# Forward pass of a hybrid convolution, attention, expert-routing and MLP stack

A Trainium2 kernel in Tile, and a series of changes to it. Each change is traced through the code, then its result is given.

The activations stay transposed in SBUF as `xT`, eight blocks of 128 features by 256 tokens, and the stages `even`, `peer`, `odd`, `peer`, `mix2` and `mlp` run in turn, with projections added back by `residual`. Every weight block listed in `STREAM` is loaded by `Stream` into one of three `w_raw` slots and split into `w_hi` and `w_lo`, so that `mm3` recovers precision with three matmuls. In `even`, two sets of generators are interleaved with the projections: `flow` advances one step per `flow.step()`, and `bg` emits Vector work such as the convolution taps as far as a credit in nanoseconds allows. Accumulators sit in PSUM under the tags `pj`, `pa` and `acc0` to `acc3`. The code order under `manual_schedule`, tracked reads and writes, and the slot counts of each tag order the work.

## The inputs

The reference program's inputs, by name, type and shape:

~~~text
x: float32 [1, 256, 1024]
ev_norm_mix: float32 [1, 1024]
ev_w_in: float32 [1, 1024, 2576]
ev_conv_w: float32 [1, 31, 512]
ev_conv_b: float32 [1, 512]
ev_conv_ln_g: float32 [1, 512]
ev_conv_ln_b: float32 [1, 512]
ev_gate_w2: float32 [1, 16, 256]
ev_gate_b: float32 [1, 256]
ev_gla_norm_g: float32 [1, 128]
ev_w_out: float32 [1, 1024, 1024]
od_norm_mix: float32 [1, 1024]
od_w_in: float32 [1, 1024, 3088]
od_fgate_b: float32 [1, 16]
od_q_norm_g: float32 [1, 64]
od_k_norm_g: float32 [1, 64]
od_w_out: float32 [1, 1024, 1024]
ffn_norm: float32 [2, 1024]
peer_wq: float32 [2, 1024, 2048]
peer_keys: float32 [2, 8, 2, 128, 128]
peer_u: float32 [2, 16384, 1024]
peer_v: float32 [2, 16384, 1024]
mix_norm_2: float32 [1, 1024]
w_in_2: float32 [1, 1024, 3840]
q_norm_2: float32 [1, 64]
k_norm_2: float32 [1, 64]
sinks_2: float32 [1, 8]
sgu_norm_2: float32 [1, 512]
w_s_2: float32 [1, 8, 128, 128]
b_s_2: float32 [1, 8, 128]
w_oa_2: float32 [1, 512, 1024]
w_ob_2: float32 [1, 512, 1024]
w_out_2: float32 [1, 1024, 1024]
ffn_norm_2: float32 [1, 1024]
w_up_2: float32 [1, 1024, 5632]
conv_w_2: float32 [1, 3, 5632]
conv_b_2: float32 [1, 5632]
w_down_2: float32 [1, 2816, 1024]
~~~

## The kernel

This version passes the check below. Parts that the changes do not touch are left out, as marked.

~~~python
from collections import deque
from contextlib import ExitStack
import numpy as np
import concourse.bass as bass
import concourse.tile as tile
from concourse import mybir
from concourse._compat import with_exitstack
F32 = mybir.dt.float32
F32R = mybir.dt.float32r
BF16 = mybir.dt.bfloat16
I32 = mybir.dt.int32
U32 = mybir.dt.uint32
AF = mybir.ActivationFunctionType
OP = mybir.AluOpType
AX = mybir.AxisListType
PSUM = bass.MemoryType.PSUM
P = 128
S = 256
D = 1024
KD = 8
EPS = 1e-6
NEG = -1e30
NFF = 22
NUP = 44
CONVW = 31
NCAND = 50
NCH = 128
LEVELS = (32, 16, 8, 4, 2, 1)
ACT_HOT = 3
G_COST = 1500
E_SLACK = 1500
CONV_PE = 8
U_SLACK = 1500
def _cols(v):
    return np.asarray(v).reshape(-1, P).T
def _blk_t(w):
    c = w.shape[1] // P
    return w.reshape(KD, P, c, P).transpose(2, 1, 0, 3).reshape(c, P, KD * P)
def _layout_cols():
    names = [("ev_norm", 8), ("od_norm", 8), ("ffn0", 8), ("ffn1", 8), ("mix2", 8), ("ffn2", 8),
             ("convw", 4 * CONVW), ("convb", 4), ("lng", 4), ("lnb", 4), ("glag", 1),
             ("odq", 1), ("odk", 1), ("q2", 1), ("k2", 1), ("sinks", 8),
             ("cw2", 3 * NUP), ("cb2", NUP), ("fgb", 16)]
    off, at = {}, 0
    for n, w in names:
        off[n] = (at, w)
        at += w
    return off, at
COLS, NCOLS = _layout_cols()
def _head_perm():
    order = []
    for i in range(4):
        for h in (i, i + 4):
            order.extend(range(h * 64, (h + 1) * 64))
    return np.array(order)
def _constants():
    i = np.arange(P)
    ident = np.eye(P, dtype=np.float32)
    ones = np.ones((P, P), np.float32)
    bd64 = (i[:, None] // 64 == i[None, :] // 64).astype(np.float32)
    upper = (i[:, None] <= i[None, :]).astype(np.float32)
    tri64 = upper * bd64 / 16.0
    iota = np.broadcast_to(i.astype(np.float32), (P, P))
    causal = np.where(i[:, None] >= i[None, :], 0.0, NEG).astype(np.float32)
    lm = []
    for half in LEVELS:
        blk = i // (2 * half)
        second = (i // half) % 2
        lm.append(((blk[:, None] == blk[None, :]) & (second[:, None] == 0) & (second[None, :] == 1)))
    lm.append(i[:, None] == i[None, :])
    lmask = np.stack(lm, 1).astype(np.float32).reshape(P, 7 * P)
    qi = i[:, None]
    kj = np.arange(2 * P)[None, :]
    dist = qi + P - kj
    valid = (dist >= 0) & (dist < P)
    slopes = np.exp2(-8.0 * (np.arange(8, dtype=np.float32) + 1.0) / 8)
    alibi = np.where(valid[:, None, :], -slopes[None, :, None] * dist[:, None, :].astype(np.float32), NEG)
    sel = np.zeros((P, 16, P), np.float32)
    for h in range(16):
        sel[h, h, :] = 1.0
    return {
        "c_base": np.concatenate([ident, ones, bd64, upper, tri64, iota, causal], 1).astype(np.float32),
        "c_lmask": lmask,
        "c_alibi": alibi.astype(np.float32).reshape(P, 8 * 2 * P),
        "c_sel": sel[:16].reshape(16, 16 * P),
    }
def _pairs():
    out = []
    for a in range(16):
        for b in range(16):
            if (a + 1) * (b + 1) <= 16:
                out.append((a, b))
    return out
# ... lines 94 to 98 left out
    def rep(a, n):
        return np.broadcast_to(np.asarray(a).reshape(1, -1), (P, n))
# ... lines 101 to 150 left out
STREAM = [("s_even", 28), ("s_wq0", 16), ("s_u0", NCH), ("s_v0", NCH), ("s_odd", 32), ("s_wq1", 16),
          ("s_u1", NCH), ("s_v1", NCH), ("s_mix2", 46), ("s_up", NUP), ("s_down", NFF)]
class Background:
    def __init__(self):
        self.q = deque()
        self.credit = 0.0
    def add(self, gen):
        self.q.append(gen)
    def _one(self):
        try:
            return next(self.q[0])
        except StopIteration:
            self.q.popleft()
            return 0.0
    def run(self, ns):
        if not self.q:
            self.credit = 0.0
            return
        self.credit += ns
        while self.q and self.credit > 0:
            self.credit -= self._one()
    def drain(self):
        while self.q:
            self._one()
        self.credit = 0.0
class Flow:
    def __init__(self):
        self.active = []
    def add(self, gen):
        self.active.append(gen)
    def step(self):
        self.active = [g for g in self.active if next(g, self) is not self]
    def drain(self):
        while self.active:
            self.step()
class Stream:
    def __init__(self, nc, pool, aps, raw, parts, look):
        self.nc, self.pool, self.aps = nc, pool, aps
        self.raw_n, self.parts_n, self.look = raw, parts, look
        self.raws, self.split = deque(), deque()
        self.i_dma = self.i_split = self.i_use = 0
        self.n = len(aps)
    def _dma(self):
        t = self.pool.tile([P, D], F32, tag="w_raw", name="w_raw", bufs=self.raw_n)
        self.nc.sync.dma_start(t, self.aps[self.i_dma])
        self.raws.append(t)
        self.i_dma += 1
    def _split(self):
        nc = self.nc
        while self.i_dma < min(self.n, self.i_split + self.raw_n):
            self._dma()
        raw = self.raws.popleft()
        hi = self.pool.tile([P, D], F32R, tag="w_hi", name="w_hi", bufs=self.parts_n)
        lo = self.pool.tile([P, D], F32R, tag="w_lo", name="w_lo", bufs=self.parts_n)
        nc.scalar.activation(hi, raw, AF.Copy)
        nc.vector.tensor_sub(lo, raw, hi.bitcast(F32))
        self.split.append((hi, lo))
        self.i_split += 1
    def prime(self):
        while self.i_split < min(self.n, self.i_use + self.look):
            self._split()
    def get(self):
        self.i_use += 1
        while self.i_split < min(self.n, self.i_use + self.look):
            self._split()
        return self.split.popleft()
@with_exitstack
def body(ctx: ExitStack, tc: tile.TileContext, a, out, phases=(0, 6)):
    nc = tc.nc
    ctx.enter_context(tc.manual_schedule())
    base = ctx.enter_context(tc.tile_pool(name="base", bufs=1))
    ring = ctx.enter_context(tc.tile_pool(name="ring", bufs=1))
    psum = ctx.enter_context(tc.tile_pool(name="psum", bufs=1, space=PSUM))
    def pj(name="pj"):
        return psum.tile([P, 512], F32, tag="pj", name=name, bufs=2)
    def pa(name="pa"):
        return psum.tile([P, 512], F32, tag="pa", name=name, bufs=2)
    def acc(i, name="acc"):
        return psum.tile([P, 512], F32, tag=f"acc{i}", name=f"{name}{i}")
    xT = base.tile([P, KD, S], F32, name="xT")
    cols = base.tile([P, NCOLS], F32, name="cols")
    cb = base.tile([P, 7 * P], F32, name="cb")
    epst = base.tile([P, 1], F32, name="epst")
    nc.sync.dma_start(xT, a["xT"])
    nc.gpsimd.dma_start(cb, a["c_base"])
    nc.gpsimd.dma_start(cols, a["colp"])
    scr = base.tile([P, 1], F32, name="scr")
    nc.vector.memset(epst, EPS)
    ident, ones, bd64, upper, tri64, iota, causal = [cb[:, i * P:(i + 1) * P] for i in range(7)]
    def col(name, i=0, n=1):
        at, w = COLS[name]
        assert i + n <= w
        return cols[:, at + i:at + i + n]
    aps = []
    for name, n in STREAM:
        for i in range(n):
            aps.append(a[name][i])
    st = Stream(nc, ring, aps, raw=3, parts=3, look=2)
    bg = Background()
    flow = Flow()
    def mm(o, l, r, start, stop):
        nc.tensor.matmul(o, l, r, start=start, stop=stop, skip_group_check=True)
    def mm3(o, l, r, start, stop):
        mm(o, l[0], r[0], start, False)
        mm(o, l[0], r[1], False, False)
        mm(o, l[1], r[0], False, stop)
    def split_to(hi, lo, src):
        nc.scalar.activation(hi, src, AF.Copy)
        nc.vector.tensor_sub(lo, src, hi.bitcast(F32))
    def new_h(pool):
        return (pool.tile([P, KD, S], F32R, name="h_hi", tag="h_hi"),
                pool.tile([P, KD, S], F32R, name="h_lo", tag="h_lo"))
    def preload(func):
        nc.scalar.activation(scr, epst, func)
    def bcast_rows(o, src):
        nc.tensor.transpose(o, src.to_broadcast([P, P]), ident)
    def norm_h(pool, gain, room=None):
        h = new_h(pool)
        if room is None:
            room = pool.tile([P, 4, S], F32, name="n_room")
        ps = pa("n_ps")
        for k in range(KD):
            sq = room[:, k % 2]
            nc.scalar.activation(sq, xT[:, k], AF.Square)
            for tb in range(2):
                mm(ps[:, tb:tb + 1], sq[:, tb * P:(tb + 1) * P], ones[:, 0:1], k == 0 and tb == 0, k == KD - 1)
        rs = base.tile([P, 2], F32, name="n_rs", tag="n_rs")
        nc.scalar.activation(rs, ps[:, 0:2], AF.Sqrt, bias=epst, scale=1.0 / D)
        nc.vector.reciprocal(rs, rs)
        rb = pa("n_rb")
        for tb in range(2):
            bcast_rows(rb[:, tb * P:(tb + 1) * P], rs[:, tb:tb + 1])
        for k in range(KD):
            t = room[:, 2 + k % 2]
            nc.vector.scalar_tensor_tensor(t, xT[:, k], col(gain, k), rb[:, :S], op0=OP.mult, op1=OP.mult)
            split_to(h[0][:, k], h[1][:, k], t)
        return h
    def proj_t(h, o, ks=tuple(range(KD)), w=None, w_off=0):
        if w is None:
            w = st.get()
        for k in ks:
            wk = [t[:, w_off + k * P:w_off + (k + 1) * P] for t in w]
            mm3(o, wk, [t[:, k] for t in h], k == ks[0], k == ks[-1])
    def out_proj(y, ks=tuple(range(KD))):
        for n in range(KD):
            ps = pj("wo")
            proj_t(y, ps[:, :S], ks)
            residual(n, ps[:, :S])
            if n == KD - 3:
                preload(AF.Sqrt)
    def proj_small(h, w, o, m):
        for k in range(KD):
            wk = [t[:, k * m:(k + 1) * m] for t in w]
            mm3(o, wk, [t[:, k] for t in h], k == 0, k == KD - 1)
    def residual(n, ps):
        nc.vector.tensor_add(xT[:, n], xT[:, n], ps)
    def even():
        with ExitStack() as es:
            sp = es.enter_context(tc.tile_pool(name="ev", bufs=1))
            tp = es.enter_context(tc.tile_pool(name="ev_t", bufs=2))
            gw = sp.tile([P, KD * 16], F32, name="glrw")
            gw2 = sp.tile([17, S], F32, name="gw2")
            lmask = sp.tile([P, 7, P], F32, name="lmask")
            nc.gpsimd.dma_start(gw, a["glrw"])
            nc.gpsimd.dma_start(gw2, a["gw2"])
            nc.gpsimd.dma_start(lmask, a["c_lmask"].rearrange("p (l t) -> p l t", l=7))
            h = norm_h(sp, "ev_norm")
            f2 = lambda t: t.rearrange("p a b -> p (a b)")
            y = (sp.tile([P, KD, S], F32R, name="y_hi"), sp.tile([P, KD, S], F32R, name="y_lo"))
            ub = sp.tile([P, 4, 30 + S], F32, name="ub")
            yc = sp.tile([P, 4, S], F32, name="yc")
            nc.vector.memset(ub[:, :, 0:30], 0.0)
            kT = sp.tile([P, 2, S], F32, name="kT")
            qT = sp.tile([P, 2, S], F32, name="qT")
            bT = sp.tile([P, 2, S], F32, name="bT")
            vn = sp.tile([P, 2, 512], F32, name="vn")
            sr = sp.tile([P, 4, S], F32, name="sr")
            eb = sp.tile([P, 2, S], F32, name="eb")
            qe = sp.tile([P, 2, S], F32, name="qe")
            kd = sp.tile([P, 2, S], F32, name="kd")
            kdn = sp.tile([P, 2, S], F32, name="kdn")
            stt = sp.tile([P, 2, 3, P], F32, name="state")
            zs = [sp.tile([P, 2, S], F32, name=f"z{half}") for half in LEVELS]
            def decays():
                gws = (sp.tile([P, KD * 16], F32R, name="gws_h"), sp.tile([P, KD * 16], F32R, name="gws_l"))
                split_to(gws[0], gws[1], gw)
                yield
                glr = sp.tile([17, S], F32, name="glr")
                nc.vector.memset(glr, 1.0)
                ps = pa("glr_ps")
                proj_small(h, gws, ps[:16, :S], 16)
                yield
                nc.scalar.activation(glr[:16], ps[:16, :S], AF.Copy)
                yield
                la = sp.tile([P, 2, S], F32, name="la")
                ps = pa("z_ps")
                for tb in range(2):
                    mm(ps[:, tb * S:(tb + 1) * S], glr[:, tb * P:(tb + 1) * P], gw2, tb == 0, tb == 1)
                yield
                zab = tp.tile([P, 512], F32, name="zab", tag="t512")
                nc.scalar.activation(zab, ps, AF.Abs)
                nc.scalar.activation(zab, zab, AF.Exp, scale=-1.0)
                nc.scalar.activation(zab, zab, AF.Ln, bias=1.0)
                nc.vector.scalar_tensor_tensor(f2(la), ps, 0.0, zab, op0=OP.min, op1=OP.subtract)
                yield
                ps = pa("b_ps")
                for p in range(2):
                    for tb in range(2):
                        mm(ps[:, p * S + tb * P:p * S + (tb + 1) * P], la[:, tb, p * P:(p + 1) * P], tri64,
                           p + tb == 0, p + tb == 2)
                yield
                nc.vector.tensor_copy(f2(bT), ps)
                yield
            def conv(c):
                for j in range(CONV_PE, CONVW):
                    nc.vector.scalar_tensor_tensor(yc[:, c], ub[:, c, j:j + S], col("convw", c * CONVW + j),
                                                   yc[:, c], op0=OP.mult, op1=OP.add)
                    yield 400
            def conv_pe(c, pe):
                for j in range(CONV_PE):
                    dg = tp.tile([P, P], F32, name="dg", tag="dg", bufs=4)
                    nc.scalar.activation(dg, ident, AF.Copy, scale=col("convw", c * CONVW + j))
                    mm(pe, dg, ub[:, c, j:j + S], j == 0 and c % 2 == 0, j == CONV_PE - 1)
                    if j % 2:
                        yield
                nc.vector.tensor_scalar(yc[:, c], pe, col("convb", c), None, op0=OP.add)
                bg.add(conv(c))
            flow.add(decays())
            pe = [acc(2, "pe"), acc(3, "pe")]
            for c in range(4):
                pv = pj("aval")
                proj_t(h, pv[:, :S])
                flow.step()
                bg.run(E_SLACK)
                pg = pj("agate")
                proj_t(h, pg[:, :S])
                sg = tp.tile([P, S], F32, name="sg", tag="t256")
                nc.scalar.activation(sg, pg[:, :S], AF.Sigmoid)
                nc.vector.tensor_mul(ub[:, c, 30:], pv[:, :S], sg)
                flow.add(conv_pe(c, pe[c // 2][:, (c % 2) * S:(c % 2 + 1) * S]))
                flow.step()
                bg.run(E_SLACK)
            for t, scale in ((kT, 1.0), (qT, 0.125)):
                for p in range(2):
                    ps = pj("kq")
                    proj_t(h, ps[:, :S])
                    nc.scalar.activation(t[:, p], ps[:, :S], AF.Copy, scale=scale)
                    flow.step()
                    bg.run(E_SLACK)
            flow.drain()
            def levels():
                nc.scalar.activation(f2(eb), f2(bT), AF.Exp)
                b4 = f2(bT).rearrange("p (c t) -> p c t", t=64)
                nc.vector.tensor_sub(f2(kd).rearrange("p (c t) -> p c t", t=64),
                                     b4[:, :, 63:64].to_broadcast([P, 8, 64]), b4)
                nc.scalar.activation(f2(kd), f2(kd), AF.Exp)
                nc.vector.tensor_mul(f2(qe), f2(qT), f2(eb))
                nc.vector.tensor_mul(f2(kd), f2(kd), f2(kT))
                yield
                ps = pa("kd_ps")
                for tb in range(2):
                    for p in range(2):
                        nc.tensor.transpose(ps[:, tb * S + p * P:tb * S + (p + 1) * P],
                                            kd[:, p, tb * P:(tb + 1) * P], ident)
                nc.scalar.activation(f2(kdn), ps, AF.Copy)
                v4 = lambda t, half: f2(t).rearrange("p (b s t) -> p b s t", s=2, t=half)
                for half, z in zip(LEVELS, zs):
                    nb = 512 // (2 * half)
                    bb = f2(bT).rearrange("p (b t) -> p b t", t=2 * half)
                    nc.vector.tensor_sub(f2(z).rearrange("p (b t) -> p b t", t=2 * half), bb,
                                         bb[:, :, half - 1:half].to_broadcast([P, nb, 2 * half]))
                    zz = v4(z, half)
                    nc.scalar.activation(zz[:, :, 0], zz[:, :, 0], AF.Exp, scale=-1.0)
                    nc.scalar.activation(zz[:, :, 1], zz[:, :, 1], AF.Exp)
                    if half in (16, 4):
                        yield
                yield
                for half, z in zip(LEVELS, zs):
                    zz = v4(z, half)
                    nc.vector.tensor_mul(zz[:, :, 0], zz[:, :, 0], v4(kT, half)[:, :, 0])
                    nc.vector.tensor_mul(zz[:, :, 1], zz[:, :, 1], v4(qT, half)[:, :, 1])
                    if half in (16, 4):
                        yield
            flow.add(levels())
            va = [acc(0, "va"), acc(1, "va")]
            for j in range(4):
                w = st.get()
                for kk in range(2):
                    k = 2 * j + kk
# ... lines 440 to 444 left out
            for tb in range(2):
                nc.scalar.activation(vn[:, tb], va[tb], AF.Copy)
            flow.drain()
            def states():
                for c in range(3):
# ... lines 450 to 457 left out
                    for p in range(2):
                        if c == 0:
                            nc.vector.tensor_copy(stt[:, p, 0], ps[:, p * P:(p + 1) * P])
                        else:
                            nc.vector.scalar_tensor_tensor(stt[:, p, c], stt[:, p, c - 1],
                                                           eb[:, p, c * 64 + 63:c * 64 + 64],
                                                           ps[:, p * P:(p + 1) * P], op0=OP.mult, op1=OP.add)
                    yield
            zl = [(z, z) for z in zs] + [(kT, qT)]
            oT = [acc(0, "oT"), acc(1, "oT")]
            started = set()
            def inner(hd, tb):
                p, e = divmod(hd, 2)
                pr = slice(e * 64, (e + 1) * 64)
                ts = slice(tb * P, (tb + 1) * P)
                pm = [pj("pm"), pa("pm")] if tb else [acc(2, "pm"), acc(3, "pm")]
                for l, (za, zb) in enumerate(zl):
                    mm(pm[l // 4][:, (l % 4) * P:(l % 4 + 1) * P], za[pr, p, ts], zb[pr, p, ts],
                       l % 4 == 0, True)
                yield
                sm = tp.tile([P, 7, P], F32, name="sm", tag="sm", bufs=3)
                nc.vector.tensor_mul(f2(sm[:, :4]), pm[0], f2(lmask[:, :4]))
                nc.vector.tensor_mul(f2(sm[:, 4:]), pm[1][:, :3 * P], f2(lmask[:, 4:]))
                yield
                for l in range(7):
                    mm(oT[p][:, e * S + tb * P:e * S + (tb + 1) * P], vn[:, tb, hd * P:(hd + 1) * P], sm[:, l],
                       p not in started, l == 6)
                    started.add(p)
                for c in (2 * tb, 2 * tb + 1):
                    if c > 0:
                        mm(oT[p][:, e * S + c * 64:e * S + (c + 1) * 64], stt[pr, p, c - 1],
                           qe[pr, p, c * 64:(c + 1) * 64], False, True)
                yield
            flow.add(states())
            for hd in range(4):
                ps = pj("r")
                proj_t(h, ps[:, :S])
                nc.scalar.activation(sr[:, hd], ps[:, :S], AF.Silu)
                flow.step()
                bg.run(E_SLACK / 2)
                for tb in range(2):
                    flow.add(inner(hd, tb))
                    flow.step()
                    bg.run(E_SLACK / 2)
            preload(AF.Sqrt)
            flow.drain()
            ps = pa("o_ps")
            for p in range(2):
                sq = tp.tile([P, 512], F32, name="osq", tag="t512")
                nc.scalar.activation(sq, oT[p], AF.Square)
                for i in range(4):
                    mm(ps[:, 4 * p + i:4 * p + i + 1], sq[:, i * P:(i + 1) * P], ones[:, 0:1], p + i == 0, True)
            rs = tp.tile([P, 8], F32, name="ors", tag="ors")
            nc.scalar.activation(rs, ps[:, 0:8], AF.Sqrt, bias=epst, scale=1.0 / P)
            nc.vector.reciprocal(rs, rs)
            bg.run(3000)
            for p in range(2):
                rb = acc(2 + p, "rb")
                for i in range(4):
                    bcast_rows(rb[:, i * P:(i + 1) * P], rs[:, 4 * p + i:4 * p + i + 1])
                g = f2(sr[:, 2 * p:2 * p + 2])
                nc.vector.tensor_mul(g, g, rb)
                t = tp.tile([P, 512], F32, name="oy", tag="t512")
                nc.vector.scalar_tensor_tensor(t, oT[p], col("glag"), g, op0=OP.mult, op1=OP.mult)
                split_to(f2(y[0][:, 4 + 2 * p:6 + 2 * p]), f2(y[1][:, 4 + 2 * p:6 + 2 * p]), t)
            bg.drain()
            st2 = tp.tile([P, 4], F32, name="cst", tag="cst")
            ps = pa("mu_ps")
            for c in range(4):
                for tb in range(2):
                    mm(ps[:, tb:tb + 1], yc[:, c, tb * P:(tb + 1) * P], ones[:, 0:1], c + tb == 0, c == 3)
            nc.vector.tensor_scalar(st2[:, 0:2], ps[:, 0:2], 1.0 / 512, None, op0=OP.mult)
            mb = pa("mu_b")
            for tb in range(2):
                bcast_rows(mb[:, tb * P:(tb + 1) * P], st2[:, tb:tb + 1])
            sq = sp.tile([P, 4, S], F32, name="csq")
            ps = pa("var_ps")
            for c in range(4):
                nc.vector.tensor_sub(yc[:, c], yc[:, c], mb[:, :S])
                nc.scalar.activation(sq[:, c], yc[:, c], AF.Square)
                for tb in range(2):
                    mm(ps[:, tb:tb + 1], sq[:, c, tb * P:(tb + 1) * P], ones[:, 0:1], c + tb == 0, c == 3)
            nc.scalar.activation(st2[:, 2:4], ps[:, 0:2], AF.Sqrt, bias=epst, scale=1.0 / 512)
            preload(AF.Silu)
            nc.vector.reciprocal(st2[:, 2:4], st2[:, 2:4])
            rb = pa("rs_b")
            for tb in range(2):
                bcast_rows(rb[:, tb * P:(tb + 1) * P], st2[:, 2 + tb:3 + tb])
            for c in range(4):
                nc.vector.tensor_mul(yc[:, c], yc[:, c], rb[:, :S])
                nc.scalar.activation(sq[:, c], yc[:, c], AF.Silu, scale=col("lng", c), bias=col("lnb", c))
                split_to(y[0][:, c], y[1][:, c], sq[:, c])
            out_proj(y, (4, 5, 6, 7, 0, 1, 2, 3))
    def peer(l):
        with ExitStack() as es:
            sp = es.enter_context(tc.tile_pool(name=f"pe{l}", bufs=1))
            tp = es.enter_context(tc.tile_pool(name=f"pe_t{l}", bufs=2))
            X = sp.tile([P, NCH, S], F32, name="X")
            NT = 12
            tail = X.rearrange("p c t -> p (c t)")
            cur = [NCH * S]
            def carve(n):
                cur[0] -= n
                return tail[:, cur[0]:cur[0] + n]
# ... lines 562 to 576 left out
            e1 = carve(256)
            e2 = carve(256)
            gsum = carve(16)
            eqt = [carve(16 * NCAND).rearrange("p (r n) -> p r n", n=NCAND) for _ in range(2)]
            first_temp = cur[0] // S
            nc.gpsimd.dma_start(keys, a[f"keys{l}"])
            h = norm_h(sp, f"ffn{l}", room=X[:, 0:4])
            routed = sp.tile([P, 4, S], F32, name="routed")
            e1T, ne1T, e2T, gT = [routed[:, i] for i in range(4)]
            def topk(b, tb):
                e, hd = b % 2, b // 2
                s, s2 = sc[:, b, tb], sc2[tb]
                vv, ii = v16[:, tb, e, hd], iu[:, tb, e, hd]
                nc.vector.max(vv[:, 0:8], s)
                nc.vector.match_replace(s2, vv[:, 0:8], s, -3.0e38)
                nc.vector.max(vv[:, 8:16], s2)
                yield 600
                nc.vector.max_index(ii[:, 0:8], vv[:, 0:8], s)
                nc.vector.max_index(ii[:, 8:16], vv[:, 8:16], s2)
                yield 400
            def route():
                nc.vector.tensor_copy(i16.rearrange("p t e h r -> p (t e h r)"),
                                      iu.rearrange("p t e h r -> p (t e h r)"))
                nc.vector.tensor_scalar(i16[:, :, 0].rearrange("p t h r -> p t (h r)"),
                                        i16[:, :, 0].rearrange("p t h r -> p t (h r)"), 128.0, None, op0=OP.mult)
                yield 600
                for src, dst in ((v16, cand), (i16, pay)):
                    for tb in range(2):
# ... lines 605 to 617 left out
                        assert at + 8 == NCAND
                        yield 1200
                for g in range(16):
                    c2 = cand2[g % 2]
# ... lines 622 to 625 left out
                    nc.vector.max_index(pu[:, g, 8:16], gv[:, g, 8:16], c2)
                    yield 650
                nc.vector.tensor_copy(pf, pu)
                for g in range(16):
                    eq = eqt[g % 2]
                    nc.vector.tensor_tensor(eq, iota[:, 0:NCAND].unsqueeze(1).to_broadcast([P, 16, NCAND]),
                                            pf[:, g].unsqueeze(2).to_broadcast([P, 16, NCAND]), op=OP.is_equal)
                    nc.vector.tensor_tensor(eq, eq, pay[:, g].unsqueeze(1).to_broadcast([P, 16, NCAND]), op=OP.mult)
                    nc.vector.tensor_reduce(ef[:, g], eq, axis=AX.X, op=OP.add)
                    yield 2700
# ... lines 636 to 657 left out
            GT = 4
            def gates():
                def onehots(t0):
                    o1 = tp.tile([P, GT, P], F32, name="o1", tag="o1")
                    o2 = tp.tile([P, GT, P], F32, name="o2", tag="o2")
# ... lines 663 to 674 left out
                def products(o1, o2):
                    g = pa("g")
                    for i in range(GT):
                        mm(g[:, i * P:(i + 1) * P], o1[:, i], o2[:, i], i == 0, i == GT - 1)
                    return g
                def put(t0, g):
                    gt = g.rearrange("p (t c) -> p c t", t=GT)
                    c = done["c"]
                    if c > 0:
                        nc.vector.tensor_mul(X[:, 0:c, t0:t0 + GT], gt[:, 0:c], X[:, 0:c, t0:t0 + GT])
                    if c < NCH:
                        nc.vector.tensor_copy(X[:, c:NCH, t0:t0 + GT], gt[:, c:NCH])
                    done["t"] = t0 + GT
# ... lines 688 to 697 left out
            def score(b):
                ps = pa("sc_ps")
                for tb in range(2):
                    mm(ps[:, tb * P:(tb + 1) * P], qT[:, b, tb * P:(tb + 1) * P], keys[:, b * P:(b + 1) * P],
                       tb == 0, tb == 1)
                nc.scalar.activation(sc[:, b].rearrange("p t n -> p (t n)"), ps[:, :S], AF.Copy)
                for tb in range(2):
                    bg.add(topk(b, tb))
# ... lines 706 to 715 left out
            for c in range(NCH):
# ... lines 717 to 724 left out
                if td > 0:
                    gl = tp.tile([P, S], F32, name="gl", tag="gl")
# ... lines 727 to 732 left out
            def wsplit(c):
                j = c % KD
                wh, wl = h[0][:, j:j + 2], h[1][:, j:j + 2]
                split_to(wh.rearrange("p a b -> p (a b)"), wl.rearrange("p a b -> p (a b)"),
                         X[:, c:c + 2].rearrange("p a b -> p (a b)"))
                wq.append((wh, wl))
# ... lines 739 to 752 left out
    def odd():
        with ExitStack() as es:
            sp = es.enter_context(tc.tile_pool(name="od", bufs=1))
            tp = es.enter_context(tc.tile_pool(name="od_t", bufs=2))
            h = norm_h(sp, "od_norm")
            fw = sp.tile([P, KD * 16], F32, name="fzw")
            nc.gpsimd.dma_start(fw, a["fzw"])
            sel = sp.tile([16, 16, P], F32, name="sel")
            nc.gpsimd.dma_start(sel, a["c_sel"].rearrange("p (h t) -> p h t", h=16))
            fws = (sp.tile([P, KD * 16], F32R, name="fws_h"), sp.tile([P, KD * 16], F32R, name="fws_l"))
# ... lines 763 to 768 left out
            z = sp.tile([P, 2, 16], F32, name="fz")
            for tb in range(2):
                nc.vector.tensor_add(z[:, tb], ps[:, tb * 16:(tb + 1) * 16], col("fgb", 0, 16))
            zab = sp.tile([P, 2, 16], F32, name="fzab")
# ... lines 773 to 775 left out
            lf = sp.tile([P, 2, 16], F32, name="lf")
# ... lines 777 to 779 left out
            vn = sp.tile([P, 2, D], F32, name="vn")
# ... lines 781 to 796 left out
            cq = sp.tile([P, 2, 16], F32, name="cq")
            nc.vector.tensor_copy(f2(cq), ps[:, 0:32])
            nck = sp.tile([16, S], F32, name="nck")
            nc.vector.tensor_scalar(nck, ps[0:16, 64:64 + S], -1.0, None, op0=OP.mult)
            qk = sp.tile([P, 16, S], F32, name="qk")
            sq = sp.tile([P, 16, S], F32, name="qk_sq")
# ... lines 803 to 817 left out
            y = (sp.tile([P, KD, S], F32R, name="y_hi"), sp.tile([P, KD, S], F32R, name="y_lo"))
            for b in range(8):
                po = acc(2 + b % 2, "po")
                for e in range(2):
# ... lines 822 to 830 left out
                    mx = tp.tile([P, 4], F32, name="mx", tag="mx", bufs=4)
                    pb = tp.tile([P, 3, P], F32, name="pb", tag="pb", bufs=3)
# ... lines 833 to 847 left out
                    pts = tp.tile([P, 3, P], F32, name="pts", tag="pts", bufs=3)
# ... lines 849 to 858 left out
    def mix2():
        with ExitStack() as es:
            sp = es.enter_context(tc.tile_pool(name="m2", bufs=1))
            tp = es.enter_context(tc.tile_pool(name="m2_t", bufs=2))
            h = norm_h(sp, "mix2")
            alibi = sp.tile([P, 8, S], F32, name="alibi")
            nc.gpsimd.dma_start(alibi, a["c_alibi"].rearrange("p (h t) -> p h t", h=8))
            sgug = sp.tile([P, 512], F32, name="sgug")
            nc.gpsimd.dma_start(sgug, a["sgug"])
            wsT = sp.tile([P, 8, P], F32, name="wsT")
            nc.gpsimd.dma_start(wsT, a["wsT"].rearrange("p (g t) -> p g t", g=8))
            bs = sp.tile([1, 8, P], F32, name="bs")
# ... lines 871 to 874 left out
            qk = sp.tile([P, 5, S], F32, name="qk")
            sq = sp.tile([P, 5, S], F32, name="qk_sq")
# ... lines 877 to 881 left out
            vn = sp.tile([P, 2, P], F32, name="vn")
# ... lines 883 to 889 left out
            sv = sp.tile([P, 2, 512], F32, name="sv")
# ... lines 891 to 904 left out
            su = sp.tile([P, 4, S], F32, name="su")
# ... lines 906 to 909 left out
            ssq = sp.tile([P, 2], F32, name="ssq")
            for tb in range(2):
                t = tp.tile([P, 512], F32, name="svsq", tag="t512")
# ... lines 913 to 927 left out
            ya = (sp.tile([P, 4, S], F32R, name="ya_hi"), sp.tile([P, 4, S], F32R, name="ya_lo"))
            yg = (sp.tile([P, 4, S], F32R, name="yg_hi"), sp.tile([P, 4, S], F32R, name="yg_lo"))
            ys = sp.tile([P, 4, S], F32, name="ys")
# ... lines 931 to 940 left out
            def attend(b):
                po = acc(2 + b % 2, "po")
                for e in range(2):
# ... lines 944 to 951 left out
                    mx = tp.tile([P, 6], F32, name="mx", tag="mx", bufs=4)
                    pb = tp.tile([P, 3, P], F32, name="pb", tag="pb", bufs=3)
# ... lines 954 to 969 left out
                    pts = tp.tile([P, 3, P], F32, name="pts", tag="pts", bufs=3)
# ... lines 971 to 976 left out
            gt = sp.tile([P, 16, S], F32, name="gt")
# ... lines 978 to 985 left out
            for nm, y in (("a", ya), ("b", yg)):
                for j in range(4):
                    w = st.get()
                    for r in range(2):
                        n = 2 * j + r
# ... lines 991 to 994 left out
                        else:
                            nc.vector.tensor_mul(gt[:, 8 + n], gt[:, 8 + n], ps[:, :S])
                            nc.vector.tensor_add(gt[:, n], gt[:, n], gt[:, 8 + n])
                            split_to(h[0][:, n], h[1][:, n], gt[:, n])
            for n in range(KD):
                ps = pj("wo")
                proj_t(h, ps[:, :S])
                residual(n, ps[:, :S])
    def mlp():
        with ExitStack() as es:
            sp = es.enter_context(tc.tile_pool(name="ml", bufs=1))
            tp = es.enter_context(tc.tile_pool(name="ml_t", bufs=2))
            h = norm_h(sp, "ffn2")
            m = (sp.tile([P, NFF, S], F32R, name="m_hi"), sp.tile([P, NFF, S], F32R, name="m_lo"))
            def conv(ps, b):
                z = tp.tile([P, S], F32, name="z", tag="z", bufs=4)
                w = lambda j: col("cw2", 3 * b + j)
                nc.scalar.activation(z, ps[:, :S], AF.Identity, scale=w(2), bias=col("cb2", b))
                for j in (1, 0):
                    s = 2 - j
                    nc.vector.scalar_tensor_tensor(z[:, s:], ps[:, :S - s], w(j), z[:, s:], op0=OP.mult, op1=OP.add)
                return z
            for i in range(NFF):
                zz = []
                for e in range(2):
                    ps = pj("up")
                    proj_t(h, ps[:, :S])
                    zz.append(conv(ps, i + e * NFF))
                sg = tp.tile([P, S], F32, name="sg", tag="sg")
                nc.scalar.activation(sg, zz[0], AF.Silu)
                nc.vector.tensor_mul(sg, sg, zz[1])
                split_to(m[0][:, i], m[1][:, i], sg)
            w = None
            for n in range(KD):
                ps = pj("dn")
                for i in range(NFF):
                    f = n * NFF + i
                    if f % 8 == 0:
                        w = st.get()
                    mm3(ps[:, :S], [t[:, (f % 8) * P:(f % 8 + 1) * P] for t in w], [t[:, i] for t in m],
                        i == 0, i == NFF - 1)
                residual(n, ps[:, :S])
                nc.sync.dma_start(out[:, n], xT[:, n])
    st.prime()
    steps = [even, lambda: peer(0), odd, lambda: peer(1), mix2, mlp]
    for f in steps[phases[0]:phases[1]]:
        f()
    if phases[1] < len(steps):
        nc.sync.dma_start(out, xT)
def kernel(**inputs):
    import concourse.bacc as bacc
    from concourse.bass_utils import run_bass_kernel_spmd
    arrays = host_layout(inputs)
    nc = bacc.Bacc("TRN2", target_bir_lowering=False, num_devices=1)
    aps = {k: nc.dram_tensor(f"in_{k}", x.shape, F32, kind="ExternalInput").ap() for k, x in arrays.items()}
    out = nc.dram_tensor("out_xT", (P, KD, S), F32, kind="ExternalOutput").ap()
    with tile.TileContext(nc) as tc:
        body(tc, aps, out)
    r = run_bass_kernel_spmd(nc, [{f"in_{k}": x for k, x in arrays.items()}], core_ids=[0])
    y = r.results[0]["out_xT"]
    return np.ascontiguousarray(y.transpose(2, 1, 0).reshape(1, S, D))
~~~

## The check

Each version is built for the chip and then run in the instruction-level simulator with its race detector on. The run must end, and the outputs must be finite and agree with the reference within bounds. A version can fail by a data race (a PSUM bank conflict among them), a semaphore race, a deadlock, NaN or inf, wrong values, a read of memory that it has not written, or a refusal by the build. The simulator fills memory that was never written with NaN and refuses most reads of bytes that still belong to an earlier tile. Tile gives a tile its slot at its first write; tiles of one tag take their slots in the order in which the code first writes them, while other ready work may be reordered; a deadlock over slots is found when the kernel is built.

## Change 1, to the kernel above

~~~diff
--- before.py
+++ after.py
@@ -209,9 +209,9 @@
     def prime(self):
         while self.i_split < min(self.n, self.i_use + self.look):
             self._split()
-    def get(self):
+    def get(self, held=0):
         self.i_use += 1
-        while self.i_split < min(self.n, self.i_use + self.look):
+        while self.i_split < min(self.n, self.i_use + min(self.look, self.parts_n - 1 - held)):
             self._split()
         return self.split.popleft()
 @with_exitstack
@@ -231,9 +231,10 @@
     cols = base.tile([P, NCOLS], F32, name="cols")
     cb = base.tile([P, 7 * P], F32, name="cb")
     epst = base.tile([P, 1], F32, name="epst")
-    nc.sync.dma_start(xT, a["xT"])
-    nc.gpsimd.dma_start(cb, a["c_base"])
-    nc.gpsimd.dma_start(cols, a["colp"])
+    for k in range(0, KD, 2):
+        nc.sync.dma_start(xT[:, k:k + 2], a["xT"][:, k:k + 2])
+    nc.scalar.dma_start(cb, a["c_base"])
+    nc.scalar.dma_start(cols, a["colp"])
     scr = base.tile([P, 1], F32, name="scr")
     nc.vector.memset(epst, EPS)
     ident, ones, bd64, upper, tri64, iota, causal = [cb[:, i * P:(i + 1) * P] for i in range(7)]
~~~

The change gives `get` a `held` argument that bounds its lookahead by `parts_n`, loads `xT` in four two-block DMAs, and issues the `cb` and `cols` loads from the scalar queue. Two things are to be checked: whether `get` at its default `held` never needs more than three `w_hi` and `w_lo` slots, and whether every reader of `xT`, `cb` and `cols` follows the DMAs that fill what it reads.

With `held=0` the bound is min(2, 3 - 1 - 0) = 2, equal to `self.look`, so every call splits exactly the blocks it split under the old line. After `self.i_use += 1` the block handed out and two queued blocks are live, which makes three `w_hi`/`w_lo` pairs for `bufs=self.parts_n`, and that is 3. The newest pair takes the slot of the block handed out before, whose matmuls stand ahead of this call in the printed loops. The need is the same as in the version above, which passes.

The DMAs at k = 0, 2, 4 and 6 write blocks 0 to 7 of `xT`, two each. `Square` in `norm_h` reads one block, `xT[:, k]`, and the framework makes it wait for the DMA recorded as that block's writer. `cb` is first read as `ones` and `ident`, `cols` through `col`; these readers carry the same recorded dependency whichever queue issues the load. All three tiles own their slots in `base` and have no earlier user, so the DMAs wait for nothing. Both sides are F32, so the scalar queue has no cast to perform.

Verdict: it passes the check.

Result: the version passed the check.

## Change 2, to the kernel above

~~~diff
--- before.py
+++ after.py
@@ -28,7 +28,7 @@
 LEVELS = (32, 16, 8, 4, 2, 1)
 ACT_HOT = 3
 G_COST = 1500
-E_SLACK = 1500
+E_SLACK = 1800
 CONV_PE = 8
 U_SLACK = 1500
 def _cols(v):
@@ -319,6 +319,7 @@
             y = (sp.tile([P, KD, S], F32R, name="y_hi"), sp.tile([P, KD, S], F32R, name="y_lo"))
             ub = sp.tile([P, 4, 30 + S], F32, name="ub")
             yc = sp.tile([P, 4, S], F32, name="yc")
+            yp = sp.tile([P, 4, S], F32, name="yp")
             nc.vector.memset(ub[:, :, 0:30], 0.0)
             kT = sp.tile([P, 2, S], F32, name="kT")
             qT = sp.tile([P, 2, S], F32, name="qT")
@@ -362,7 +363,10 @@
                 nc.vector.tensor_copy(f2(bT), ps)
                 yield
             def conv(c):
-                for j in range(CONV_PE, CONVW):
+                nc.vector.tensor_scalar(yc[:, c], ub[:, c, CONV_PE:CONV_PE + S], col("convw", c * CONVW + CONV_PE),
+                                        col("convb", c), op0=OP.mult, op1=OP.add)
+                yield 300
+                for j in range(CONV_PE + 1, CONVW):
                     nc.vector.scalar_tensor_tensor(yc[:, c], ub[:, c, j:j + S], col("convw", c * CONVW + j),
                                                    yc[:, c], op0=OP.mult, op1=OP.add)
                     yield 400
@@ -373,8 +377,7 @@
                     mm(pe, dg, ub[:, c, j:j + S], j == 0 and c % 2 == 0, j == CONV_PE - 1)
                     if j % 2:
                         yield
-                nc.vector.tensor_scalar(yc[:, c], pe, col("convb", c), None, op0=OP.add)
-                bg.add(conv(c))
+                nc.scalar.activation(yp[:, c], pe, AF.Copy)
             flow.add(decays())
             pe = [acc(2, "pe"), acc(3, "pe")]
             for c in range(4):
@@ -387,6 +390,7 @@
                 sg = tp.tile([P, S], F32, name="sg", tag="t256")
                 nc.scalar.activation(sg, pg[:, :S], AF.Sigmoid)
                 nc.vector.tensor_mul(ub[:, c, 30:], pv[:, :S], sg)
+                bg.add(conv(c))
                 flow.add(conv_pe(c, pe[c // 2][:, (c % 2) * S:(c % 2 + 1) * S]))
                 flow.step()
                 bg.run(E_SLACK)
@@ -521,6 +525,7 @@
                 nc.vector.scalar_tensor_tensor(t, oT[p], col("glag"), g, op0=OP.mult, op1=OP.mult)
                 split_to(f2(y[0][:, 4 + 2 * p:6 + 2 * p]), f2(y[1][:, 4 + 2 * p:6 + 2 * p]), t)
             bg.drain()
+            nc.vector.tensor_add(f2(yc), f2(yc), f2(yp))
             st2 = tp.tile([P, 4], F32, name="cst", tag="cst")
             ps = pa("mu_ps")
             for c in range(4):
~~~

The change starts each `conv(c)` from `ub` as soon as that block is written, copies the matmul taps into a new tile `yp`, adds `yp` to `yc` after `bg.drain()`, and raises `E_SLACK`. Two things are to be checked: whether `yc` and `yp` are complete in all four blocks when they are added, and whether `pe` is read out before `inner` writes `pm` under the same tags.

`conv(c)` opens with a `tensor_scalar` that writes all of `yc[:, c]` from tap 8 and the bias, then accumulates taps 9 to 30. It reads `ub[:, c]`, whose `tensor_mul` stands above `bg.add(conv(c))`. `conv_pe` sums taps 0 to 7 in `pe` and copies them to `yp[:, c]`, so 23 + 8 = 31 = `CONVW`. Once the `flow.drain()` after the `kT`/`qT` loop returns, all four `conv_pe` are exhausted; `bg.drain()` loops `while self.q` and exhausts all four `conv`, whatever `E_SLACK` granted earlier. The `tensor_add` stands below both, so it reads four complete blocks of each tile.

`pe` holds `acc2` and `acc3`, one slot each. Its only readers are the four `yp` copies, and the last of them is emitted before that same `flow.drain()` returns. `inner` is first added later, in the `hd` loop, so for their slots its `pm` matmuls wait only for reads that already stand ahead of them in the code. `conv` itself touches `ub`, `cols` and `yc`, so a slow background queue keeps no PSUM slot.

Verdict: it passes the check.

Result: the version passed the check.

## Change 3, on top of change 2

~~~diff
--- before.py
+++ after.py
@@ -28,7 +28,7 @@
 LEVELS = (32, 16, 8, 4, 2, 1)
 ACT_HOT = 3
 G_COST = 1500
-E_SLACK = 1800
+E_SLACK = 2000
 CONV_PE = 8
 U_SLACK = 1500
 def _cols(v):
@@ -231,9 +231,10 @@
     cols = base.tile([P, NCOLS], F32, name="cols")
     cb = base.tile([P, 7 * P], F32, name="cb")
     epst = base.tile([P, 1], F32, name="epst")
-    nc.sync.dma_start(xT, a["xT"])
-    nc.gpsimd.dma_start(cb, a["c_base"])
-    nc.gpsimd.dma_start(cols, a["colp"])
+    for k in range(0, KD, 2):
+        nc.sync.dma_start(xT[:, k:k + 2], a["xT"][:, k:k + 2])
+    nc.scalar.dma_start(cb, a["c_base"])
+    nc.scalar.dma_start(cols, a["colp"])
     scr = base.tile([P, 1], F32, name="scr")
     nc.vector.memset(epst, EPS)
     ident, ones, bd64, upper, tri64, iota, causal = [cb[:, i * P:(i + 1) * P] for i in range(7)]
@@ -498,11 +499,11 @@
                 proj_t(h, ps[:, :S])
                 nc.scalar.activation(sr[:, hd], ps[:, :S], AF.Silu)
                 flow.step()
-                bg.run(E_SLACK / 2)
+                bg.run(2000)
                 for tb in range(2):
                     flow.add(inner(hd, tb))
                     flow.step()
-                    bg.run(E_SLACK / 2)
+                    bg.run(2000)
             preload(AF.Sqrt)
             flow.drain()
             ps = pa("o_ps")
@@ -585,7 +586,7 @@
             eqt = [carve(16 * NCAND).rearrange("p (r n) -> p r n", n=NCAND) for _ in range(2)]
             first_temp = cur[0] // S
             nc.gpsimd.dma_start(keys, a[f"keys{l}"])
-            h = norm_h(sp, f"ffn{l}", room=X[:, 0:4])
+            h = norm_h(sp, f"ffn{l}", room=X[:, 0:KD])
             routed = sp.tile([P, 4, S], F32, name="routed")
             e1T, ne1T, e2T, gT = [routed[:, i] for i in range(4)]
             def topk(b, tb):
@@ -1040,7 +1041,6 @@
                         i == 0, i == NFF - 1)
                 residual(n, ps[:, :S])
                 nc.sync.dma_start(out[:, n], xT[:, n])
-    st.prime()
     steps = [even, lambda: peer(0), odd, lambda: peer(1), mix2, mlp]
     for f in steps[phases[0]:phases[1]]:
         f()
~~~

The change splits the `xT` load, moves the `cb` and `cols` loads to the scalar queue, sets new background budgets, passes `X[:, 0:KD]` as `room`, and removes `st.prime()`. Two things are to be checked: whether the first `get` fills the lookahead within the slots of `w_raw`, `w_hi` and `w_lo`, and whether `X[:, 0:KD]` stays clear of the live tiles that `carve` places in `X`.

Without `prime`, the first `get` has `i_use` = 1 and `i_split` = 0 and splits while `i_split` is below 1 + 2 = 3. The first `_split` loads three `w_raw` tiles. The second and third load one more each, after the `Copy` and `tensor_sub` that read the replaced tile have been emitted. Five loads thus pass through three slots, and three `w_hi`/`w_lo` pairs fill `parts=3`. `popleft` finds block 0, so the order of `STREAM` is kept.

`carve` counts `cur[0]` down from `NCH * S`, while `room` starts at block 0. This `norm_h` indexes only `room[:, k % 2]` and `room[:, 2 + k % 2]`, so blocks 0 to 3 are touched although the view spans eight. These are the same bytes as under `X[:, 0:4]`.

The four slices cover blocks 0 to 7 of `xT`, and readers of `xT`, `cb` and `cols` depend on the DMA recorded as writer. In `even` the budgets only pace `conv`; `bg.drain()` empties the queue before `yp` is added.

Verdict: it passes the check.

Result: the version passed the check.

## Change 4, on top of change 2

~~~diff
--- before.py
+++ after.py
@@ -28,7 +28,7 @@
 LEVELS = (32, 16, 8, 4, 2, 1)
 ACT_HOT = 3
 G_COST = 1500
-E_SLACK = 1800
+E_SLACK = 2300
 CONV_PE = 8
 U_SLACK = 1500
 def _cols(v):
@@ -267,23 +267,27 @@
     def norm_h(pool, gain, room=None):
         h = new_h(pool)
         if room is None:
-            room = pool.tile([P, 4, S], F32, name="n_room")
+            room = pool.tile([P, KD, S], F32, name="n_room")
         ps = pa("n_ps")
         for k in range(KD):
-            sq = room[:, k % 2]
-            nc.scalar.activation(sq, xT[:, k], AF.Square)
+            nc.scalar.activation(room[:, k], xT[:, k], AF.Square)
             for tb in range(2):
-                mm(ps[:, tb:tb + 1], sq[:, tb * P:(tb + 1) * P], ones[:, 0:1], k == 0 and tb == 0, k == KD - 1)
+                mm(ps[:, tb:tb + 1], room[:, k, tb * P:(tb + 1) * P], ones[:, 0:1], k + tb == 0, k == KD - 1)
         rs = base.tile([P, 2], F32, name="n_rs", tag="n_rs")
         nc.scalar.activation(rs, ps[:, 0:2], AF.Sqrt, bias=epst, scale=1.0 / D)
         nc.vector.reciprocal(rs, rs)
         rb = pa("n_rb")
         for tb in range(2):
             bcast_rows(rb[:, tb * P:(tb + 1) * P], rs[:, tb:tb + 1])
-        for k in range(KD):
-            t = room[:, 2 + k % 2]
-            nc.vector.scalar_tensor_tensor(t, xT[:, k], col(gain, k), rb[:, :S], op0=OP.mult, op1=OP.mult)
-            split_to(h[0][:, k], h[1][:, k], t)
+        if st.i_use == 0:
+            st.prime()
+        for k in range(KD + 1):
+            if k < KD:
+                nc.vector.scalar_tensor_tensor(room[:, k], xT[:, k], col(gain, k), rb[:, :S],
+                                               op0=OP.mult, op1=OP.mult)
+                nc.scalar.activation(h[0][:, k], room[:, k], AF.Copy)
+            if k > 0:
+                nc.vector.tensor_sub(h[1][:, k - 1], room[:, k - 1], h[0][:, k - 1].bitcast(F32))
         return h
     def proj_t(h, o, ks=tuple(range(KD)), w=None, w_off=0):
         if w is None:
@@ -498,11 +502,11 @@
                 proj_t(h, ps[:, :S])
                 nc.scalar.activation(sr[:, hd], ps[:, :S], AF.Silu)
                 flow.step()
-                bg.run(E_SLACK / 2)
+                bg.run(2000)
                 for tb in range(2):
                     flow.add(inner(hd, tb))
                     flow.step()
-                    bg.run(E_SLACK / 2)
+                    bg.run(2000)
             preload(AF.Sqrt)
             flow.drain()
             ps = pa("o_ps")
@@ -585,7 +589,7 @@
             eqt = [carve(16 * NCAND).rearrange("p (r n) -> p r n", n=NCAND) for _ in range(2)]
             first_temp = cur[0] // S
             nc.gpsimd.dma_start(keys, a[f"keys{l}"])
-            h = norm_h(sp, f"ffn{l}", room=X[:, 0:4])
+            h = norm_h(sp, f"ffn{l}", room=X[:, 0:KD])
             routed = sp.tile([P, 4, S], F32, name="routed")
             e1T, ne1T, e2T, gT = [routed[:, i] for i in range(4)]
             def topk(b, tb):
@@ -1040,7 +1044,6 @@
                         i == 0, i == NFF - 1)
                 residual(n, ps[:, :S])
                 nc.sync.dma_start(out[:, n], xT[:, n])
-    st.prime()
     steps = [even, lambda: peer(0), odd, lambda: peer(1), mix2, mlp]
     for f in steps[phases[0]:phases[1]]:
         f()
~~~

The change gives `norm_h` eight `room` blocks, delays each low-part subtraction by one iteration, moves `st.prime()` into the first `norm_h`, and alters the background budgets. Two things are to be checked: whether each `room[:, k]` keeps its value until its last reader and in `peer` overlaps no live carved tile, and whether `prime` runs before the first `get` within the slots of the weight tags.

Each `room[:, k]` is written twice. `Square` fills it for two matmuls into `ps`; the gain multiply refills it and needs `rb`, which is made from the finished `ps`. The second value is read by the `Copy` into `h[0][:, k]` and one trip later by the `tensor_sub`; no other trip writes block k, and trip 8 does the last subtraction. In `peer`, `room` is floats 0 to 2,047 of 32,768. Carved tiles are slices of `X`, so a later write to one that shares bytes with `room` would be ordered behind these reads. `keys`, 16 × 128 = 2,048 floats, is filled first, but `carve` counts down and reaches `room` only after handing out 30,720; `e1`, `e2`, `gsum` and `eqt` take 2,128, and the other temporaries, at the shapes in which the printed lines use them (`qT` and `sc` 4,096 each, the rest smaller), bring the total to about 17,000 even if all are carved.

`even` calls `norm_h` before its first `proj_t`, with `i_use` 0. `prime` splits two blocks: four loads through three `w_raw` slots, the fourth after block 0's readers were emitted, and two of three pairs. The first `get` adds the third pair. Later calls find `i_use` above 0. In `even` the budgets only pace `conv`, which `bg.drain()` finishes.

Verdict: it passes the check.

Result: the version passed the check.

## Change 5, on top of change 4

~~~diff
--- before.py
+++ after.py
@@ -28,7 +28,7 @@
 LEVELS = (32, 16, 8, 4, 2, 1)
 ACT_HOT = 3
 G_COST = 1500
-E_SLACK = 2300
+E_SLACK = 2000
 CONV_PE = 8
 U_SLACK = 1500
 def _cols(v):
@@ -231,9 +231,10 @@
     cols = base.tile([P, NCOLS], F32, name="cols")
     cb = base.tile([P, 7 * P], F32, name="cb")
     epst = base.tile([P, 1], F32, name="epst")
-    nc.sync.dma_start(xT, a["xT"])
-    nc.gpsimd.dma_start(cb, a["c_base"])
-    nc.gpsimd.dma_start(cols, a["colp"])
+    for k in range(0, KD, 2):
+        nc.sync.dma_start(xT[:, k:k + 2], a["xT"][:, k:k + 2])
+    nc.scalar.dma_start(cb, a["c_base"])
+    nc.scalar.dma_start(cols, a["colp"])
     scr = base.tile([P, 1], F32, name="scr")
     nc.vector.memset(epst, EPS)
     ident, ones, bd64, upper, tri64, iota, causal = [cb[:, i * P:(i + 1) * P] for i in range(7)]
@@ -502,11 +503,11 @@
                 proj_t(h, ps[:, :S])
                 nc.scalar.activation(sr[:, hd], ps[:, :S], AF.Silu)
                 flow.step()
-                bg.run(2000)
+                bg.run(E_SLACK / 2)
                 for tb in range(2):
                     flow.add(inner(hd, tb))
                     flow.step()
-                    bg.run(2000)
+                    bg.run(E_SLACK / 2)
             preload(AF.Sqrt)
             flow.drain()
             ps = pa("o_ps")
~~~

The change loads `xT` in four DMAs, issues the `cb` and `cols` loads from the scalar queue, lowers `E_SLACK` to 2000, and paces the `inner` loop by `E_SLACK / 2`. Two things are to be checked: whether the four slices cover `xT` and every reader waits for its slice, and whether all `conv(c)` work is finished before `yp` is added to `yc` at any background budget.

The slices start at k = 0, 2, 4 and 6 and take two blocks each, so the eight blocks of `xT` are written once, each from the same block of `a["xT"]`. The first reader of block k is the `Square` into `room[:, k]`. The framework records each slice as written by its DMA and holds the reader for the full completion count, which the Trainium skill, page "DMA: Bandwidth & Descriptors", gives as the sign that all data has landed. `ones`, `ident` and `col` are slices of `cb` and `cols` and are held for those loads in the same way.

`bg.add(conv(c))` runs once for each of the four c, after the `tensor_mul` that fills `ub[:, c, 30:]`. One generator costs 300 + 22 × 400 = 9,100, four cost 36,400. A smaller `bg.run` leaves more of this in the queue but discards nothing, since `popleft` runs only on `StopIteration`. `bg.drain()` then loops `while self.q`, and the `tensor_add` of `yp` is the next line. Late `conv` work holds no rotating slot.

Verdict: it passes the check.

Result: the version passed the check.

## Change 6, to the kernel above

~~~diff
--- before.py
+++ after.py
@@ -361,7 +361,9 @@
                 yield
                 nc.vector.tensor_copy(f2(bT), ps)
                 yield
-            def conv(c):
+            def conv(c, pe):
+                nc.vector.tensor_scalar(yc[:, c], pe, col("convb", c), None, op0=OP.add)
+                yield 400
                 for j in range(CONV_PE, CONVW):
                     nc.vector.scalar_tensor_tensor(yc[:, c], ub[:, c, j:j + S], col("convw", c * CONVW + j),
                                                    yc[:, c], op0=OP.mult, op1=OP.add)
@@ -373,8 +375,7 @@
                     mm(pe, dg, ub[:, c, j:j + S], j == 0 and c % 2 == 0, j == CONV_PE - 1)
                     if j % 2:
                         yield
-                nc.vector.tensor_scalar(yc[:, c], pe, col("convb", c), None, op0=OP.add)
-                bg.add(conv(c))
+                bg.add(conv(c, pe))
             flow.add(decays())
             pe = [acc(2, "pe"), acc(3, "pe")]
             for c in range(4):
~~~

The change moves the bias add that reads `pe` into `yc` from the end of `conv_pe` to the start of the background generator `conv`. Two things are to be checked: whether each `conv(c, pe)` reads its half of `pe` before `inner` first writes `pm` in `acc2` and `acc3`, and whether `yc[:, c]` receives the `pe` sum and bias before the remaining taps accumulate onto it.

`conv_pe(c)` ends on its fifth step, so `conv(0)` joins `bg` at the sixth `flow.step()` and `conv(3)` at the twelfth. The grants from the sixth to the twelfth total 7 × 1500 = 10,500, and a generator costs 24 × 400 = 9,600. That emits `conv(0)` and three steps of `conv(1)`, so `acc2` has been read. `conv(3)`, a reader of `acc3`, needs more than 28,800. Even an `E_SLACK` grant in each of eight `va` trips, plus two of 750 in trip `hd` = 0, reaches 24,000.

There `inner` writes `pm[1]` in `acc3`, one slot, held by `pe[1]` until `conv(3)`'s bias add. `manual_schedule` keeps code order, and the Trainium skill, page "PSUM — Partial Sum Buffer", calls the Vector queue strict FIFO. The `sm` multiply precedes that add and waits for the `pm[1]` matmul, which waits for the add: the circle is closed. Later `tensor_sub` splits stay behind it, so three `w_raw` slots stay full and the next load stops.

Inside `conv` the bias add does precede the taps.

Verdict: it deadlocks.

Result: the version deadlocked.

~~~text
DeadlockException: Deadlock detected!
Tile pm3_925 (needed by I-930, InstMatmult from kernel.py::252) is waiting for a slot of tag 'acc3' of pool 'psum' (bufs=1); all of that tag's slots are held by pe3_183.
Tile w_raw_1035 (needed by I-1036, InstDMACopy from kernel.py::195) is waiting for a slot of tag 'w_raw' (without tag= or offset=, a tile's tag is its name) of pool 'ring' (bufs=3); all of that tag's slots are held by w_raw_832, w_raw_877, w_raw_956.
If the tiles on a line above must be live at the same time, raise bufs= for their tag or give some of them another tag.
  line 1052, in kernel: with tile.TileContext(nc) as tc:
~~~

## Change 7, on top of change 1

~~~diff
--- before.py
+++ after.py
@@ -320,6 +320,7 @@
             y = (sp.tile([P, KD, S], F32R, name="y_hi"), sp.tile([P, KD, S], F32R, name="y_lo"))
             ub = sp.tile([P, 4, 30 + S], F32, name="ub")
             yc = sp.tile([P, 4, S], F32, name="yc")
+            yp = sp.tile([P, 4, S], F32, name="yp")
             nc.vector.memset(ub[:, :, 0:30], 0.0)
             kT = sp.tile([P, 2, S], F32, name="kT")
             qT = sp.tile([P, 2, S], F32, name="qT")
@@ -363,7 +364,10 @@
                 nc.vector.tensor_copy(f2(bT), ps)
                 yield
             def conv(c):
-                for j in range(CONV_PE, CONVW):
+                nc.vector.tensor_scalar(yc[:, c], ub[:, c, CONV_PE:CONV_PE + S], col("convw", c * CONVW + CONV_PE),
+                                        col("convb", c), op0=OP.mult, op1=OP.add)
+                yield 300
+                for j in range(CONV_PE + 1, CONVW):
                     nc.vector.scalar_tensor_tensor(yc[:, c], ub[:, c, j:j + S], col("convw", c * CONVW + j),
                                                    yc[:, c], op0=OP.mult, op1=OP.add)
                     yield 400
@@ -374,8 +378,7 @@
                     mm(pe, dg, ub[:, c, j:j + S], j == 0 and c % 2 == 0, j == CONV_PE - 1)
                     if j % 2:
                         yield
-                nc.vector.tensor_scalar(yc[:, c], pe, col("convb", c), None, op0=OP.add)
-                bg.add(conv(c))
+                nc.scalar.activation(yp[:, c], pe, AF.Copy)
             flow.add(decays())
             pe = [acc(2, "pe"), acc(3, "pe")]
             for c in range(4):
@@ -388,6 +391,7 @@
                 sg = tp.tile([P, S], F32, name="sg", tag="t256")
                 nc.scalar.activation(sg, pg[:, :S], AF.Sigmoid)
                 nc.vector.tensor_mul(ub[:, c, 30:], pv[:, :S], sg)
+                bg.add(conv(c))
                 flow.add(conv_pe(c, pe[c // 2][:, (c % 2) * S:(c % 2 + 1) * S]))
                 flow.step()
                 bg.run(E_SLACK)
~~~

The change starts each `conv(c)` from `ub` with the bias and tap `CONV_PE`, queues it once `ub` is written, and has `conv_pe` copy its sum into a new tile `yp`. Two things are to be checked: whether `yc` holds all `CONVW` taps when the `mu_ps` statistics read it, and whether `pe` is read out before `inner` writes `pm` in the same slots.

`conv(c)` now starts `yc[:, c]` from tap 8 and the bias and accumulates taps 9 to 30. Taps 0 to 7 are summed by `conv_pe` in `pe`. The `tensor_scalar` that carried `pe` into `yc` is gone, and the line in its place writes `yp[:, c]`. The name `yp` is new with this diff and stands in two lines, its allocation and that copy, so it has a writer and no reader. After `bg.drain()` the `mu_ps` matmuls read `yc[:, c]` directly. It holds 23 of 31 taps: each position from 23 on lacks those of its inputs that lie 23 to 30 tokens back.

The four `yp` copies are emitted before the `flow.drain()` that precedes `levels` returns, and `inner` is added later, so `acc2` and `acc3` are released before `pm` takes them. No slot blocks, and every byte read has been written, so the kernel runs to its end. Mean, variance and `Silu` are then taken of incomplete sums, reach `y[0][:, c]` and `y[1][:, c]`, and `out_proj` adds them to `xT`. The output is finite and wrong.

Verdict: it gives wrong values.

Result: the version gave wrong values.

~~~text
output 0 (1, 256, 1024): relative error 8.235e-01 (under 2e-2 is asked for); farthest at (0, 254, 1020): -2.5089945793151855 for 22.73774528503418
~~~

## Change 8, on top of change 4

~~~diff
--- before.py
+++ after.py
@@ -231,9 +231,10 @@
     cols = base.tile([P, NCOLS], F32, name="cols")
     cb = base.tile([P, 7 * P], F32, name="cb")
     epst = base.tile([P, 1], F32, name="epst")
-    nc.sync.dma_start(xT, a["xT"])
-    nc.gpsimd.dma_start(cb, a["c_base"])
-    nc.gpsimd.dma_start(cols, a["colp"])
+    for k in range(0, KD, 2):
+        nc.sync.dma_start(xT[:, k:k + 2], a["xT"][:, k:k + 2])
+    nc.scalar.dma_start(cb, a["c_base"])
+    nc.scalar.dma_start(cols, a["colp"])
     scr = base.tile([P, 1], F32, name="scr")
     nc.vector.memset(epst, EPS)
     ident, ones, bd64, upper, tri64, iota, causal = [cb[:, i * P:(i + 1) * P] for i in range(7)]
@@ -394,7 +395,6 @@
                 sg = tp.tile([P, S], F32, name="sg", tag="t256")
                 nc.scalar.activation(sg, pg[:, :S], AF.Sigmoid)
                 nc.vector.tensor_mul(ub[:, c, 30:], pv[:, :S], sg)
-                bg.add(conv(c))
                 flow.add(conv_pe(c, pe[c // 2][:, (c % 2) * S:(c % 2 + 1) * S]))
                 flow.step()
                 bg.run(E_SLACK)
~~~

The change loads `xT` in four DMAs, issues the `cb` and `cols` loads from the scalar queue, and removes the line `bg.add(conv(c))` from the loop over `c` in `even`. Two things are to be checked: whether each reader of `xT`, `cb` and `cols` follows its DMA, and whether every `yc[:, c]` has been written with its taps before `yp` is added to it.

The DMAs at k = 0, 2, 4 and 6 fill the eight blocks of `xT`, and `Square` in `norm_h` reads one block behind its slice. Readers of `ones`, `ident` and `col` depend on the `cb` and `cols` loads recorded as writers of those tiles. The loads are in order.

`even` defines `conv(c)`, whose first `tensor_scalar` is the initial write of `yc[:, c]`. The removed line was where that generator was created and queued; `conv_pe` ends with the copy into `yp[:, c]` and queues nothing. A generator function that is not called emits nothing, so each `bg.run` finds `self.q` empty and sets the credit to zero, and `bg.drain()` returns at once. The next line is `nc.vector.tensor_add(f2(yc), f2(yc), f2(yp))`. `yp` is full in four blocks, but all 1,024 floats per partition of `yc` are unwritten, and this is their first read. The simulator refuses it. On a chip the sum would take whatever the bytes held, without the bias and taps 8 to 30, so the harm is real there as well.

Verdict: it reads memory that it has not written, or goes out of bounds.

Result: the version read memory that it had not written, or went out of bounds.

~~~text
RuntimeError: Attempt to read data for sbuf tensor yc_167 (id: 29) accessed memory that's uninitialized
~~~
